# A change to a kernel

A Trainium2 kernel in raw Bass. Each change is traced through the code before it is run; then its result is given, and at the end why.

## The inputs

From the reference program:

~~~python
D_MODEL = 1024
BATCH = 1
SEQ = 256
DEPTH = 2
H_A = 8
DH_A = 128
D_CQ = 256
ROT_A = DH_A // 4
H_IDX = 8
D_IDX = 64
ROT_IDX = D_IDX // 4
TOPK_MAX = 256
Q_BLOCK = 128
ROPE_THETA = 500000.0
MAX_POS_OFFSET = 1024
N_R = 64
H_R = D_MODEL // N_R
D_R = H_R * N_R
LORA_W = 64
LORA_A = 64
LORA_V = 32
LORA_G = 128
GN_EPS = 64e-5
D_FF = ((8 * D_MODEL // 3 + 127) // 128) * 128
CONV_W = 3
LN_EPS = 1e-5
ATT_SIZES = (D_CQ, DH_A, DH_A, D_IDX, H_IDX)
RWKV_SIZES = (D_R, D_R, D_R, LORA_W, LORA_A, LORA_G)
N_ATT = sum(ATT_SIZES)
N_GATE = 2 * D_MODEL
N_RWKV = sum(RWKV_SIZES)
N_IN0 = N_ATT + N_GATE + N_RWKV
N_IN = N_IN0 + LORA_V
kernel_name = 'hybrid_dsa_rwkv7_deepnorm_trunk'
~~~

The reference program's inputs, by name, type and shape:

~~~text
x: float32 [1, 256, 1024]
positions: int32 [1, 256]
w_in0: float32 [1024, 5960]
w_in_rest: float32 [1, 1024, 5992]
b_gate: float32 [2, 2048]
g_cq: float32 [2, 256]
w_uq: float32 [2, 256, 1024]
w_iq: float32 [2, 256, 512]
g_ik: float32 [2, 64]
b_ik: float32 [2, 64]
w_oa: float32 [2, 1024, 1024]
mu_rwkv: float32 [2, 3328]
mu_vres: float32 [1, 32]
w0: float32 [2, 1024]
w2: float32 [2, 64, 1024]
a0: float32 [2, 1024]
a2: float32 [2, 64, 1024]
v0: float32 [1, 1024]
v2: float32 [1, 32, 1024]
g2: float32 [2, 128, 1024]
k_k: float32 [2, 1024]
k_a: float32 [2, 1024]
r_k: float32 [2, 16, 64]
g_lnx: float32 [2, 1024]
b_lnx: float32 [2, 1024]
w_ob: float32 [2, 1024, 1024]
w_out: float32 [2, 1024, 1024]
ln1_g: float32 [2, 1024]
ln1_b: float32 [2, 1024]
w_up: float32 [2, 1024, 5632]
conv_w: float32 [2, 3, 2816]
conv_b: float32 [2, 2816]
w_down: float32 [2, 2816, 1024]
ln2_g: float32 [2, 1024]
ln2_b: float32 [2, 1024]
~~~

## The kernel

This version passes the check below. Parts that the changes do not touch are left out, as marked.

~~~python
import math
from contextlib import ExitStack
import numpy as np
# ... lines 4 to 9 stand in the diff
ACT = mybir.ActivationFunctionType
AX = mybir.AxisListType.X
P = 128
D = 1024
T = 256
DEPTH = 2
TT = T // P
KB = D // P
ALPHA = (2 * DEPTH) ** 0.25
H_A, DH_A, D_CQ, ROT_A = 8, 128, 256, 32
# ... lines 20 to 25 left out
D_FF = ((8 * D // 3 + 127) // 128) * 128
FB = D_FF // P
N_ATT = D_CQ + 2 * DH_A + D_IDX + H_IDX
N_GATE = 2 * D
# ... lines 30 to 34 left out
CH = 64
NCH = T // CH
GROUPS = 4
GB = KB // GROUPS
NU = GB * NCH
NEG = -1e30
TAKEN = -3e38
RING = 4
def stream_order(layer):
# ... lines 44 to 50 left out
    s += [("oa", i) for i in range(KB)] + [("ob", i) for i in range(KB)] + [("out", i) for i in range(KB)]
    for i in range(FB):
        s += [("up", i), ("up", FB + i)]
    s += [("down", i) for i in range(FB)]
    return s
def rkv_slots(g):
# ... lines 57 to 62 stand in the diff
NCPAR = sum(w for _, w in CPAR)
DPAR = [("omu", 27), ("hw0", 8), ("ha0", 8), ("hv0", 8), ("hgate", 16), ("hka", 8), ("omhka", 8)]
DPAR_AT = {n: sum(w for _, w in DPAR[:i]) for i, (n, _) in enumerate(DPAR)}
# ... lines 66 to 71 left out
class Steps:
    def __init__(self, sem, names):
        self.sem, self.names, self.value, self.next = sem, names, {}, 0
# ... lines 75 to 77 left out
    def __call__(self, r, name):
        return self.sem, self.value[r, name]
    def inc(self, r, name):
        self.next += 1
        assert self.value[r, name] == self.next, (r, name, self.value[r, name], self.next)
        return self.sem, 1
def trunk(nc, x_in, pos_in, stream, lora_in, cpar_in, rpar_in, const_in, masks_in, out):
    ctx = ExitStack()
# ... lines 86 to 91 stand in the diff
        def bank(n):
            return ps[:, n, :]
        def units(n):
            return ps[:, n:n + 2, :].rearrange("p k (u s) -> p (k u) s", s=P)
        def unit64(n):
            return ps[:, n, :].rearrange("p (u s) -> p u s", s=CH)
        def tok(n):
# ... lines 99 to 108 stand in the diff
        lora = sb("lora", [P, 3, T])
        cpar = sb("cpar", [P, DEPTH, NCPAR])
        dpar = sb("dpar", [P, NDPAR])
        const = sb("const", [P, NCONST])
        masks = sb("masks", [P, 2, LEVELS, CH], U32)
# ... lines 114 to 126 left out
        pT = scratch[:, 768:1536].rearrange("p (a n) -> p a n", a=2)
        sines = sb("sines", [P, 2, TT, NFR])
        ang = sb("ang", [P, 3, TT, NFR])
# ... lines 130 to 151 stand in the diff
        pend = sb("pend", [P, 2, GB, NCH])
        yt = sb("yt", [P, NU, CH])
        sq = W
        bv = sb("bv", [P, GB, T])
        ssm, rn, rnT = sb("ssm", [P, 8]), sb("rn", [P, 8]), sb("rnT", [8, P])
# ... lines 157 to 165 stand in the diff
        def by_unit(t):
            return t.rearrange("p b (c s) -> p (b c) s", s=CH)
        def vs(r):
            g = r % GROUPS
            return v_first[:, GB * g:GB * g + GB, :] if r < GROUPS else vs_own[:, :, :]
# ... lines 171 to 183 left out
        landed = [sem(f"slot{i}_landed") for i in range(RING)]
        slot_used = sem("slot_used")
        inputs_in = sem("inputs_in")
        lora_landed = sem("lora_landed")
        rows_landed = sem("rows_landed")
        stored = sem("stored")
        zeroed = sem("zeroed")
        tables_dve = sem("tables_dve")
        kid_half = sem("kid_half")
        tables = sem("tables")
        def used(l, kind, i):
            return slot_used, SLOT_AT[l, kind, i] + 1
        def pair_slots(n):
            kind, i = n
            return {"lora": [("lora", 0), ("lora", 1)], "vres": [("vres", 0)],
                    "rkv": [("rkv", 8 * (i % 3) + GB * (i // 3) + b) for b in range(GB)],
                    "gate": [("gate", 2 * i), ("gate", 2 * i + 1)],
                    "oa": [("oa", 2 * i), ("oa", 2 * i + 1)], "ob": [("ob", 2 * i), ("ob", 2 * i + 1)],
                    "up": [("up", i), ("up", FB + i)]}[kind]
        pairs = []
        for l in L2:
            seen = []
            for s in stream_order(l):
                kind, i = s
                n = {"lora": ("lora", 0), "vres": ("vres", 0), "rkv": ("rkv", i % 8 // 2 * 3 + i // 8),
                     "gate": ("gate", i // 2), "oa": ("oa", i // 2), "ob": ("ob", i // 2),
                     "up": ("up", i % FB)}.get(kind)
                if n and n not in seen:
                    seen.append(n)
            pairs += [(l, n) for n in seen]
        pair_at = {n: d for d, n in enumerate(pairs)}
        def pair_done(l, n):
# ... lines 216 to 232 stand in the diff
        dve_x = by_layer("dve_x", [f"mix{i}" for i in range(4)]
                         + sum([[f"{w}add", f"{w}st", f"{w}mv", f"{w}c", f"{w}n"] for w in "AB"], []))
        act_lora = by_layer("act_lora", ["tanh"])
        pool_x = by_layer("pool_x", ["Aeps", "A", "Beps", "B"])
        pe_att = by_layer("pe_att", ["cqT", "kT", "qiT", "qT"] + [f"s{i}" for i in range(6)]
# ... lines 238 to 249 left out
        pe_prep = Steps(sem("pe_prep"), [["zw", "za"] + (["zv"] if r >= GROUPS else []) + ["ss", "rnT", "rnx"]
                                         for r in range(R)])
        act_prep = Steps(sem("act_prep"), [["kk2", "thw", "tha", "P", "Pp", "iP", "kt"]
                                           + (["thv"] if r >= GROUPS else []) for r in range(R)])
        dve_prep = Steps(sem("dve_prep"), [["s", "cum", "cp", "pend", "ss", "rnT"]
# ... lines 255 to 269 left out
        dve_y = by_round("dve_y", ["m", "m2", "yc", "v8", "yr", "yb1", "yb"])
# ... lines 271 to 274 left out
        def _(sp):
            sp.dma_start(x_tok[:, :, :], x_in.rearrange("(a p) d -> p a d", p=P)).then_inc(inputs_in, 16)
            sp.dma_start(const[:, :], const_in).then_inc(inputs_in, 16)
            for n in range(RING):
                sp.dma_start(ring[:, n, :], stream[n]).then_inc(landed[n], 16)
# ... lines 280 to 293 stand in the diff
        @block.gpsimd
        def _(pool):
            def zero_bd(l):
# ... lines 297 to 303 stand in the diff
                for t in again:
                    last = pool.memset(t[:, :, :], 0.0)
                last.then_inc(zeroed, 1)
# ... lines 307 to 314 left out
            def norm_rows(l, w):
# ... lines 316 to 318 left out
                else:
                    pool.wait_ge(*dve_x(l, "An"))
# ... lines 321 to 324 left out
            def norm_rsqrt(l, w):
                pool.wait_ge(*dve_x(l, f"{w}mv"))
# ... lines 327 to 338 left out
            for l in L2:
# ... lines 340 to 348 left out
                pool.tensor_tensor(small[:, 8:12], small[:, 4:8], half[:, 0:4], ALU.pow
                                   ).then_inc(*pool_att.inc(l, "rs"))
                head_norm(GROUPS * l)
                for g in range(GROUPS):
                    r = GROUPS * l + g
                    pool.wait_ge(*dve_prep(r, "arc"))
# ... lines 355 to 358 left out
                    for name, dst, j, h in steps:
                        pool.tensor_copy(dst[q64(h), :, q64(h)], arc[q64(h), :, j, :]).then_inc(*pool_bd.inc(r, name))
# ... lines 361 to 363 left out
                    pool.wait_ge(*dve_y(r, "v8"))
# ... lines 365 to 374 left out
        def _(pe):
            def slot(l, kind, i):
                n = SLOT_AT[l, kind, i]
                pe.wait_ge(landed[n % RING], 16 * (n // RING + 1))
                return ring[:, n % RING, :]
            def pair_pieces(l, n, rhs):
                d = pair_at[l, n]
                dst = tok(d % 2)
                def piece(b, name, k0):
                    if b == 0 and k0 == 0 and d >= 2:
                        pe.wait_ge(*pair_free(*pairs[d - 2]))
                    w = slot(l, *name)
                    for kb in range(k0, k0 + 4):
                        mm = pe.matmul(dst[:, b, :], w[:, kb * P:kb * P + P], rhs[:, kb, :],
                                       start=(kb == 0), stop=(kb == KB - 1))
                    if k0:
                        mm.then_inc(slot_used, 1)
                return [lambda b=b, name=name, k0=k0: piece(b, name, k0)
                        for b, name in enumerate(pair_slots(n)) for k0 in (0, 4)]
# ... lines 394 to 403 stand in the diff
                                              x_tok[:, t, (2 * i + b) * P:(2 * i + b + 1) * P], ident)
                    mm.then_inc(*pe_x.inc(l, f"{w}{i}"))
            def prep_1(r):
                l, g = divmod(r, GROUPS)
                if g == 0:
                    pe.wait_ge(*act_lora(l, "tanh"))
# ... lines 410 to 421 left out
            def prep_2(r):
# ... lines 423 to 430 left out
                pe.wait_ge(*act_prep(r, "tha"))
# ... lines 432 to 437 left out
            def prep_3(r):
                pe.wait_ge(*pool_prep(r, "rn"))
                pe.transpose(bank(7)[0:8, 128:256], rn[:, :], ident).then_inc(*pe_prep.inc(r, "rnT"))
# ... lines 441 to 449 left out
            def y_back(r):
                pe.wait_ge(*dve_y(r, "yr"))
                if (r + 1) % GROUPS:
                    pe.wait_ge(*dve_prep(r + 1, "kkn"))
# ... lines 454 to 592 left out
            for l in L2:
# ... lines 594 to 597 left out
                for c in range(5):
                    w = slot(l, "att", c)
                    n = min(P, N_ATT - c * P)
                    for t in range(TT):
                        dst = bank(2 + t)[:, c * P:c * P + n] if c < 4 else bank(4)[:, t * P:t * P + n]
# ... lines 603 to 635 left out
                mm.then_inc(slot_used, 1)
                for j in range(2):
# ... lines 638 to 644 left out
                    mm.then_inc(slot_used, 1)
# ... lines 646 to 665 left out
                r0 = GROUPS * l
                for p in (prep_1, prep_2, prep_3, prep_4):
                    p(r0)
                for g in range(GROUPS):
# ... lines 670 to 675 left out
                    gate = sum([pair_pieces(l, ("gate", 2 * g + i), xT) for i in range(2)], [])
# ... lines 677 to 683 left out
                    gaps[11].append(lambda: att_values(l, g))
                    def fill(n):
                        for p in gaps[n]:
# ... lines 687 to 714 stand in the diff
                act.wait_ge(*pair_done(l, n))
                src = tok(pair_at[l, n] % 2)
                for b, m in enumerate(blocks):
                    last = act.activation(dst[:, b, :], src[:, b, :], ACT.Identity, scale=dp("omu", m))
                last.then_inc(*act_dense.inc(l, n))
            def rkv(l, g, t):
# ... lines 721 to 724 left out
                dst = [rs[:, :, :], ks[:, :, :], vs(r)][t]
                shift_scaled(l, ("rkv", 3 * g + t), dst, [8 * t + GB * g + b for b in range(GB)])
            def gate(l, i):
                act.wait_ge(*pair_done(l, ("gate", i)))
                src = tok(pair_at[l, ("gate", i)] % 2)
                for b in range(2):
                    last = act.activation(gates[:, 2 * i + b, :], src[:, b, :], ACT.Tanh, scale=0.5,
                                          bias=dp("hgate", 2 * i + b))
                last.then_inc(*act_dense.inc(l, ("gate", i)))
# ... lines 734 to 740 stand in the diff
                if r:
                    act.wait_ge(*pe_wkv(r - 1, "bonus"))
                for b in range(GB):
                    last = act.activation(tmp[:, b, :], ks[:, b, :], ACT.Square, scale=cp(l, "k_k", GB * g + b))
                last.then_inc(*act_prep.inc(r, "kk2"))
            def prep_tanh(r, what, bias, dst, src):
                g = r % GROUPS
                act.wait_ge(*pe_prep(r, {"thw": "zw", "tha": "za", "thv": "zv"}[what]))
# ... lines 749 to 751 left out
            def prep_exp(r):
                g = r % GROUPS
                act.wait_ge(*dve_prep(r, "cp"))
                act.activation(flat(dA), flat(dB), ACT.Exp, scale=-DECAY).then_inc(*act_prep.inc(r, "P"))
                act.activation(flat(dC), flat(dC), ACT.Exp, scale=-DECAY).then_inc(*act_prep.inc(r, "Pp"))
                act.activation(flat(dB), flat(dB), ACT.Exp, scale=DECAY).then_inc(*act_prep.inc(r, "iP"))
                act.wait_ge(*pe_prep(r, "ss"))
                act.wait_ge(*act_prep(r, "tha"))
# ... lines 760 to 777 left out
            def att_pT(l, g):
                act.wait_ge(*pe_att(l, f"pT{g}"))
                act.copy(pT, ps[:, 6:8, 0:384]).then_inc(*act_att.inc(l, f"pT{g}"))
            def att_o(l, g):
                act.wait_ge(*pe_att(l, f"o{g}"))
                act.copy(oT[:, 2 * g:2 * g + 2, :], tok(6)).then_inc(*act_att.inc(l, f"o{g}"))
            def levels(r, lev):
                act.wait_ge(*pe_wkv(r, f"W{lev}"))
# ... lines 786 to 788 left out
                act.copy(W_bd[q64(0), :, q64(0)], unit64(2)[q64(0)]).then_inc(*act_wkv.inc(r, f"W{lev}"))
# ... lines 790 to 796 left out
            for l in L2:
                r0 = GROUPS * l
                xT_out(l, "T")
                act.wait_ge(*used(l, "att", 4))
# ... lines 801 to 845 left out
                for i in range(6):
# ... lines 847 to 849 left out
                    act.activation(rel[:, i % 2, :], bank(2 + i % 2), ACT.Relu).then_inc(*act_att.inc(l, f"s{i}"))
# ... lines 851 to 856 left out
                for g in range(GROUPS):
# ... lines 858 to 864 left out
                    act.copy(X[:, :, :], stack.unsqueeze(1).broadcast_to([P, NU, CH])).then_inc(*act_wkv.inc(r, "reset"))
                    act.wait_ge(*(dve_prep(r, "v") if l else dve_dense(l, ("rkv", 3 * g + 2))))
# ... lines 867 to 870 left out
                    act.copy(Vc[:, :, :], unit64(7)).then_inc(*act_wkv.inc(r, "Vc"))
# ... lines 872 to 882 left out
                    if g:
                        act.wait_ge(*dve_y(r - 1, "yb"))
                    act.copy(gT[:, :, :], tok(7)).then_inc(*act_wkv.inc(r, "g"))
# ... lines 886 to 908 left out
                    if nxt and l:
                        prep_tanh(r + 1, "thv", "hv0", kkn, 6)
                    z_out(r, 2)
                    z_out(r, 3)
                    gate(l, 2 * g + 1)
                    act.wait_ge(*pe_wkv(r, f"y{NCH - 1}"))
# ... lines 915 to 922 stand in the diff
                    n = ("up", i)
# ... lines 924 to 934 stand in the diff
                dve.wait_ge(*act_dense(l, n))
                src = tok(pair_at[l, n] % 2)
                for b, m in enumerate(blocks):
                    last = dve.scalar_tensor_tensor(out=dst[:, b, 1:T], in0=src[:, b, 0:T - 1], scalar=cp(l, "mu", m),
                                                    in1=dst[:, b, 1:T], op0=ALU.mult, op1=ALU.add)
                last.then_inc(*dve_dense.inc(l, n))
            def rkv(l, g, t):
                dst = [rs[:, :, :], ks[:, :, :], vs(GROUPS * l + g)][t]
# ... lines 943 to 957 left out
            def prep_decay(r):
# ... lines 959 to 961 left out
                dve.tensor_scalar(flat(dA), flat(dA), 0.5, 0.5, ALU.mult, ALU.add).then_inc(*dve_prep.inc(r, "s"))
                dve.wait_ge(*dve_prep(r, "s"))
                dve.tensor_tensor_scan(flat(dB), C["scan"], flat(dA), 0.0, ALU.mult, ALU.add).then_inc(*dve_prep.inc(r, "cum"))
                dve.wait_ge(*dve_prep(r, "cum"))
                dve.tensor_tensor(flat(dC), flat(dB), flat(dA), ALU.subtract).then_inc(*dve_prep.inc(r, "cp"))
            def prep_sum(r):
                dve.wait_ge(*act_prep(r, "P"))
                dve.tensor_copy(pend[:, r % 2, :, :], dA[:, :, CH - 1::CH]).then_inc(*dve_prep.inc(r, "pend"))
                dve.wait_ge(*pe_prep(r, "ss"))
                dve.tensor_scalar(ssm[:, :], bank(7)[:, 0:8], 1e-24, None, ALU.max).then_inc(*dve_prep.inc(r, "ss"))
            def prep_rn(r):
                dve.wait_ge(*pe_prep(r, "rnT"))
                dve.tensor_copy(rnT[:, :], bank(7)[0:8, 128:256]).then_inc(*dve_prep.inc(r, "rnT"))
# ... lines 975 to 991 left out
            def prep_rest(r):
# ... lines 993 to 997 left out
                last.then_inc(*dve_prep.inc(r, "kkn"))
                dve.wait_ge(*act_prep(r, "kt"))
                dve.wait_ge(*dve_prep(r, "kkn"))
                dve.tensor_tensor(flat(ks), flat(ks), flat(tmp), ALU.mult).then_inc(*dve_prep.inc(r, "k2"))
                dve.scalar_tensor_tensor(out=flat(tha), in0=flat(tha), scalar=1.0, in1=flat(kkn), op0=ALU.add, op1=ALU.mult
                                         ).then_inc(*dve_prep.inc(r, "kb"))
# ... lines 1004 to 1049 left out
            def level(r, lev):
                dve.wait_ge(*act_wkv(r, f"W{lev}"))
                dve.tensor_copy(W_bd[q64(1), :, q64(1)], unit64(2)[q64(1)]).then_inc(*dve_wkv.inc(r, f"W{lev}"))
                if lev < LEVELS - 1:
                    dve.wait_ge(*pe_wkv(r, f"XW{lev}"))
                    dve.copy_predicated(X[:, :, :], mask_of(1, lev), unit64(3)).then_inc(*dve_wkv.inc(r, f"X{lev}"))
# ... lines 1056 to 1060 left out
                last.then_inc(*dve_wkv.inc(r, f"Y{lev}"))
            def chunk(r, c):
# ... lines 1063 to 1065 left out
                if c < NCH - 1:
                    src = two(4)
                    dve.wait_ge(*pe_wkv(r, f"S{c}"))
                    if c:
# ... lines 1070 to 1072 left out
                        src = Sa[:, :, :]
                    dve.tensor_tensor(S[:, c % 2, :, :], src, pend[:, r % 2, :, c:c + 1].broadcast_to([P, GB, CH]), ALU.mult
                                      ).then_inc(*dve_wkv.inc(r, f"S{c}"))
            def y_center(r):
                dve.wait_ge(*act_y(r, "y"))
                dve.tensor_reduce(g8[:, 0, :], yt[:, :, :], AX, ALU.add).then_inc(*dve_y.inc(r, "m"))
                dve.wait_ge(*dve_y(r, "m"))
                dve.tensor_scalar(g8[:, 1, :], g8[:, 0, :], -1.0 / N_R, None, ALU.mult).then_inc(*dve_y.inc(r, "m2"))
                dve.wait_ge(*dve_y(r, "m2"))
                dve.tensor_tensor(yt[:, :, :], yt[:, :, :], g8[:, 1, :].unsqueeze(2).broadcast_to([P, NU, CH]), ALU.add
                                  ).then_inc(*dve_y.inc(r, "yc"))
            def y_var(r):
                dve.wait_ge(*act_y(r, "sq"))
                dve.tensor_reduce(g8[:, 2, :], sq[:, :, :], AX, ALU.add).then_inc(*dve_y.inc(r, "v8"))
            def y_scale(r):
# ... lines 1088 to 1091 left out
                last.then_inc(*dve_y.inc(r, "yr"))
            def y_out(r):
                g = r % GROUPS
                dve.wait_ge(*act_y(r, "yn"))
                dve.tensor_tensor(flat(yt), flat(yt), flat(bv), ALU.add).then_inc(*dve_y.inc(r, "yb1"))
                dve.wait_ge(*dve_y(r, "yb1"))
                dve.tensor_tensor(flat2(yb[:, GB * g:GB * g + GB, :]), flat(yt), flat(gT), ALU.mult
                                  ).then_inc(*dve_y.inc(r, "yb"))
            def bonus(r):
                dve.wait_ge(*pe_wkv(r, "bonus"))
                dve.tensor_tensor(flat(bv), bank(6), flat2(vs(r)), ALU.mult).then_inc(*dve_wkv.inc(r, "bv"))
# ... lines 1103 to 1117 left out
            def att_norm(l, g):
                dve.wait_ge(*act_att(l, f"e{g}"))
                dve.reciprocal(small[:, 40:44], small[:, 36:40]).then_inc(*dve_att.inc(l, f"rc{g}"))
                dve.wait_ge(*dve_att(l, f"rc{g}"))
                for j in range(4):
# ... lines 1123 to 1128 stand in the diff
                dve.wait_ge(*used(l, kind, n - 1))
                dve.wait_ge(*act_x(l, f"{w}ax"))
                for t in range(TT):
                    for j in range(2):
                        c = slice(512 * j, 512 * j + 512)
                        last = dve.scalar_tensor_tensor(out=x_tok[:, t, c], in0=bank(2 + 2 * t + j), scalar=s,
                                                        in1=x_tok[:, t, c], op0=ALU.mult, op1=ALU.add)
                last.then_inc(*dve_x.inc(l, f"{w}add"))
                dve.wait_ge(*dve_x(l, f"{w}add"))
# ... lines 1138 to 1140 left out
                last.then_inc(*dve_x.inc(l, f"{w}st"))
                dve.wait_ge(*dve_x(l, f"{w}st"))
                for t in range(TT):
                    last = dve.bn_aggr(ln[:, t, 12:14], ln[:, t, 0:12])
                last.then_inc(*dve_x.inc(l, f"{w}mv"))
                dve.wait_ge(*dve_x(l, f"{w}mv"))
# ... lines 1147 to 1150 left out
                last.then_inc(*dve_x.inc(l, f"{w}c"))
                dve.wait_ge(*dve_x(l, f"{w}c"))
# ... lines 1153 to 1156 left out
                last.then_inc(*dve_x.inc(l, f"{w}n"))
# ... lines 1158 to 1172 left out
            dve.tensor_scalar(a1, a1, magic, None, ALU.subtract).then_inc(tables_dve, 1)
# ... lines 1174 to 1182 left out
            for l in L2:
                r0 = GROUPS * l
                if l:
                    dve.wait_ge(*act_dense(l - 1, ("gate", 7)))
# ... lines 1187 to 1246 left out
                for i in range(6):
# ... lines 1248 to 1250 left out
                    for j, h in enumerate(heads):
                        wi = p_tok[:, t, C_IW + h:C_IW + h + 1]
                        src = rel[:, i % 2, j * n:j * n + n]
# ... lines 1254 to 1284 left out
                for g in range(GROUPS):
# ... lines 1286 to 1315 left out
                    if nxt:
                        prep_rest(r + 1)
                    y_center(r)
# ... lines 1319 to 1333 stand in the diff
                                             op1=ALU.mult).then_inc(*dve_dense.inc(l, ("ob", i)))
# ... lines 1335 to 1341 stand in the diff
                    src = tok(pair_at[l, n] % 2)
                    for k in (1, 2):
                        dve.wait_ge(*(act_dense(l, n) if k == 1 else dve_dense(l, (n, "conv1"))))
# ... lines 1345 to 1356 stand in the diff
    w = np.pad(w, ((0, 0), (0, n - w.shape[1])))
    return w.reshape(KB, P, n // P, P).transpose(2, 1, 0, 3).reshape(n // P, P, D)
def _rows(w):
# ... lines 1360 to 1388 left out
def kernel(**inputs):
# ... lines 1390 to 1392 left out
    stream = []
# ... lines 1394 to 1396 left out
    for l in range(DEPTH):
        w_in = a["w_in0"] if l == 0 else a["w_in_rest"][l - 1]
        rw = w_in[:, N_ATT + N_GATE:N_IN0]
        parts = {"att": _blocks(w_in[:, :N_ATT]), "gate": _blocks(w_in[:, N_ATT:N_ATT + N_GATE]),
# ... lines 1401 to 1425 left out
        args.append(nc.dram_tensor(name, v.shape, mybir.dt.from_np(v.dtype), kind="ExternalInput").ap())
# ... lines 1427 to 1430 left out
~~~

## The check

Each version is built for the chip and then run in the instruction-level simulator with its race detector on. The run must end, and the outputs must be finite and agree with the reference within bounds. A version can fail by a data race, a semaphore race, a deadlock, NaN or inf, wrong values, a read of memory that it has not written, or a refusal by the build. The simulator fills memory that was never written with NaN and refuses most reads of bytes that still belong to an earlier tile.

## Change 1, to the kernel above

~~~diff
--- before.py
+++ after.py
@@ -4,6 +4,7 @@
 import concourse.bass as bass
 from concourse import mybir
 F32 = mybir.dt.float32
+F32R = mybir.dt.float32r
 I32 = mybir.dt.int32
 U32 = mybir.dt.uint32
 ALU = mybir.AluOpType
@@ -57,6 +58,10 @@
     return [("rkv", 8 * t + GB * g + b) for t in range(3) for b in range(GB)]
 SLOTS = [(l, *s) for l in range(DEPTH) for s in stream_order(l)]
 SLOT_AT = {s: n for n, s in enumerate(SLOTS)}
+SPLIT = ("oa", "ob", "out", "up", "down")
+SPLITS = [s for s in SLOTS if s[1] in SPLIT]
+SPLIT_AT = {s: m for m, s in enumerate(SPLITS)}
+NS = 4
 CPAR = [("b_gate", 16), ("mu", 27), ("w0", 8), ("a0", 8), ("v0", 8), ("k_k", 8), ("k_a", 8), ("r_k", 8),
         ("g_lnx", 8), ("b_lnx", 8), ("g_cq", 2), ("conv_w", 3 * FB), ("conv_b", FB)]
 CPAR_AT = {n: sum(w for _, w in CPAR[:i]) for i, (n, _) in enumerate(CPAR)}
@@ -86,6 +91,12 @@
     with ctx:
         def sb(name, shape, dt=F32):
             return ctx.enter_context(nc.sbuf_tensor(name, shape, dt))
+        rounded = {}
+        def sb_or_parts(name, shape):
+            with nc.sbuf_tensor(f"{name}_r", shape, F32R) as t:
+                pass
+            rounded[name] = t
+            return sb(name, shape)
         def sem(name):
             return ctx.enter_context(nc.semaphore(name))
         ps = ctx.enter_context(nc.psum_tensor("ps", [P, 8, 512], F32))
@@ -99,10 +110,10 @@
             return ps[:, n, :].rearrange("p (b t) -> p b t", t=T)
         ring = sb("ring", [P, RING, D])
         x_tok = sb("x_tok", [P, TT, D])
-        xT = sb("xT", [P, KB, T])
-        gates = sb("gates", [P, 2 * KB, T])
-        yb = sb("yb", [P, KB, T])
-        oT = sb("oT", [P, H_A, T])
+        xT = sb_or_parts("xT", [P, KB, T])
+        gates = sb_or_parts("gates", [P, 2 * KB, T])
+        yb = sb_or_parts("yb", [P, KB, T])
+        oT = sb_or_parts("oT", [P, H_A, T])
         qT = oT
         v_first = sb("v_first", [P, KB, T])
         lora_w = sb("lora_w", [P, 3, D])
@@ -130,22 +141,25 @@
         pos = sb("pos", [P, TT], I32)
         posf = sb("posf", [P, TT])
         ln = sb("ln", [P, TT, 24])
-        rs, ks, vs_own = sb("rs", [P, GB, T]), sb("ks", [P, GB, T]), sb("vs", [P, GB, T])
-        dA, dB, dC = sb("dA", [P, GB, T]), sb("dB", [P, GB, T]), sb("dC", [P, GB, T])
-        tha, tmp, kkn = sb("tha", [P, GB, T]), sb("tmp", [P, GB, T]), sb("kkn", [P, GB, T])
+        rs_ks, vs_dC = sb_or_parts("rs_ks", [P, 2, GB, T]), sb_or_parts("vs_dC", [P, 2, GB, T])
+        tha_kkn, X_Y = sb_or_parts("tha_kkn", [P, 2, GB, T]), sb_or_parts("X_Y", [P, 2, NU, CH])
+        rs, ks = rs_ks[:, 0, :, :], rs_ks[:, 1, :, :]
+        vs_own, dC = vs_dC[:, 0, :, :], vs_dC[:, 1, :, :]
+        tha, kkn = tha_kkn[:, 0, :, :], tha_kkn[:, 1, :, :]
+        dA, dB, tmp = sb("dA", [P, GB, T]), sb("dB", [P, GB, T]), sb("tmp", [P, GB, T])
         gT = sb("gT", [P, GB, T])
-        arc = sb("arc", [P, NU, 2, CH])
+        arc = sb_or_parts("arc", [P, NU, 2, CH])
         qiT = arc[:, :, :, :].rearrange("p (h a) b s -> p h (a b s)", h=4)
         vtmp = scratch[:, 1024:1536]
-        a_bd, r_bd = sb("a_bd", [P, NU, P]), sb("r_bd", [P, NU, P])
-        b_bd, k_bd, v_bd = sb("b_bd", [P, NU, P]), sb("k_bd", [P, NU, P]), sb("v_bd", [P, NU, P])
+        a_bd, r_bd = sb_or_parts("a_bd", [P, NU, P]), sb_or_parts("r_bd", [P, NU, P])
+        b_bd, k_bd, v_bd = sb_or_parts("b_bd", [P, NU, P]), sb_or_parts("k_bd", [P, NU, P]), sb("v_bd", [P, NU, P])
         W_bd = k_bd
         kt_bd = v_bd
-        nT_bd, ak_bd = sb("nT_bd", [P, NU, P]), sb("ak_bd", [P, NU, P])
-        rb_bd, rk_bd = sb("rb_bd", [P, NU, P]), sb("rk_bd", [P, NU, P])
+        nT_bd, ak_bd = sb_or_parts("nT_bd", [P, NU, P]), sb_or_parts("ak_bd", [P, NU, P])
+        rb_bd, rk_bd = sb_or_parts("rb_bd", [P, NU, P]), sb_or_parts("rk_bd", [P, NU, P])
         bt_bd = sb("bt_bd", [P, NU, P])
-        Y_bd, y_bd = sb("Y_bd", [P, NU, P]), sb("y_bd", [P, NU, P])
-        X, Y, W = sb("X", [P, NU, CH]), sb("Y", [P, NU, CH]), sb("W", [P, NU, CH])
+        Y_bd, y_bd = sb_or_parts("Y_bd", [P, NU, P]), sb("y_bd", [P, NU, P])
+        X, Y, W = X_Y[:, 0, :, :], X_Y[:, 1, :, :], sb("W", [P, NU, CH])
         Vc = sb("Vc", [P, NU, CH])
         Zs, Qs, S = sb("Zs", [P, GB, CH]), sb("Qs", [P, GB, CH]), sb("S", [P, 2, GB, CH])
         Sa = sb("Sa", [P, GB, CH])
@@ -157,9 +171,26 @@
         g8 = sb("g8", [P, 5, NU])
         q_tok = [gates[:, 4 * j:4 * j + 4, :].rearrange("p (a b) s -> p a (b s)", a=TT) for j in range(2)]
         lnrow = [bt_bd[:, :, :].rearrange("p u s -> p (u s)"), v_bd[:, :, :].rearrange("p u s -> p (u s)")]
-        hid_parts = [a_bd, r_bd, b_bd, k_bd, nT_bd, ak_bd]
-        def hid(i):
-            return hid_parts[i // 4][:, 2 * (i % 4):2 * (i % 4) + 2, :].rearrange("p a b -> p (a b)")
+        def words(name):
+            t = rounded[name]
+            if len(t.shape) == 3:
+                return t[:, :, :].rearrange("p a b -> p (a b)")
+            return t[:, :, :, :].rearrange("p a b c -> p (a b c)")
+        def f32(parts):
+            return parts.bitcast(F32)
+        w_hi = [words(t) for t in ("rb_bd", "rk_bd", "Y_bd", "arc")]
+        w_lo = [words(t) for t in ("rs_ks", "vs_dC", "tha_kkn", "X_Y")]
+        o_hi = [words(t) for t in ("a_bd", "r_bd")]
+        yb_hi = [words(t) for t in ("b_bd", "k_bd")]
+        mix_hi = [rounded["gates"][:, KB + i, :] for i in range(KB)]
+        mix_lo = [rounded["gates"][:, i, :] for i in range(KB)]
+        xT_hi, xT_lo = rounded["xT"], rounded["oT"]
+        hid_hi = [words(t)[:, T * i:T * i + T] for t in ("a_bd", "r_bd", "b_bd", "k_bd", "nT_bd", "ak_bd") for i in range(4)]
+        hid_lo = ([rounded["gates"][:, i, :] for i in range(2 * KB)] + [rounded["yb"][:, i, :] for i in range(KB)])
+        def block_of(t, i):
+            return t[i // 4][:, T * (i % 4):T * (i % 4) + T]
+        def four(t, k):
+            return t[:, 4 * k:4 * k + 4, :].rearrange("p a b -> p (a b)")
         conv = [dA, dB]
         def flat(t):
             return t[:, :, :].rearrange("p a b -> p (a b)")
@@ -216,17 +247,23 @@
             return used(l, *pair_slots(n)[-1])
         shifted = ("lora", "vres", "rkv")
         act_dense = Steps(sem("act_dense"), [sum([[n] if n[0] in shifted + ("gate",) else
-                                                  [n, (n, "tanh")] if n[0] == "up" else []
+                                                  [n, (n, "tanh"), (n, "hi")] if n[0] == "up" else []
                                                   for k, n in pairs if k == l], []) for l in L2])
         dve_dense = Steps(sem("dve_dense"), [sum([[n] if n[0] in shifted + ("oa", "ob") else
-                                                  [(n, "conv1"), (n, "conv"), (n, "silu"), n] if n[0] == "up" else []
+                                                  [(n, "conv1"), (n, "conv"), (n, "silu"), (n, "whole"), n] if n[0] == "up" else []
                                                   for k, n in pairs if k == l], []) for l in L2])
         def pair_free(l, n):
-            return act_dense(l, n) if n[0] == "gate" else dve_dense(l, n)
+            return act_dense(l, n) if n[0] == "gate" else dve_dense(l, (n, "whole") if n[0] == "up" else n)
         def by_layer(name, steps):
             return Steps(sem(name), [steps] * DEPTH)
         def by_round(name, steps):
             return Steps(sem(name), [steps] * R)
+        per_layer = len(SPLITS) // DEPTH
+        act_split = by_layer("act_split", list(range(per_layer)))
+        dve_split = by_layer("dve_split", list(range(per_layer)))
+        parts = ["o", "yb"] + [f"mix{i}" for i in range(4)]
+        act_parts = by_layer("act_parts", parts)
+        dve_parts = by_layer("dve_parts", parts + [f"x{i}" for i in range(4)])
         pe_x = by_layer("pe_x", [f"T{i}" for i in range(4)] + [f"U{i}" for i in range(4)])
         act_x = by_layer("act_x", [f"T{i}" for i in range(4)] + ["Aax"] + [f"U{i}" for i in range(4)] + ["Bax"])
         dve_par = by_layer("dve_par", ["dpar", "lsig"])
@@ -280,14 +317,27 @@
             sp.dma_start(pos[:, :], pos_in).then_inc(inputs_in, 16)
             sp.dma_start(flat(cpar), cpar_in).then_inc(inputs_in, 16)
             sp.dma_start(masks[:, :, :, :].rearrange("p a l c -> p (a l c)"), masks_in).then_inc(inputs_in, 16)
-            with sp.Fori(1, len(SLOTS) // RING) as i:
-                for n in range(RING):
-                    sp.wait_ge(slot_used, i * RING + (n + 1 - RING))
-                    sp.dma_start(ring[:, n, :], stream[bass.ds(i * RING + n, 1)].rearrange("a p d -> p (a d)")
-                                 ).then_inc(landed[n], 16)
-            for n in range(len(SLOTS) // RING * RING, len(SLOTS)):
-                sp.wait_ge(slot_used, n + 1 - RING)
-                sp.dma_start(ring[:, n % RING, :], stream[n]).then_inc(landed[n % RING], 16)
+            def refill(n, k, wait, value):
+                sp.wait_ge(wait, value)
+                src = stream[n] if isinstance(n, int) else stream[bass.ds(n, 1)].rearrange("a p d -> p (a d)")
+                sp.dma_start(ring[:, k, :], src).then_inc(landed[k], 16)
+            n = RING
+            while n < len(SLOTS):
+                split = SLOTS[n - RING] in SPLIT_AT
+                end = n
+                while end < len(SLOTS) and (SLOTS[end - RING] in SPLIT_AT) == split:
+                    end += 1
+                wait = dve_split.sem if split else slot_used
+                less = n - SPLIT_AT[SLOTS[n - RING]] - 1 if split else RING - 1
+                first, last = -(-n // RING), end // RING
+                for m in range(n, first * RING):
+                    refill(m, m % RING, wait, m - less)
+                with sp.Fori(first, last) as i:
+                    for k in range(RING):
+                        refill(i * RING + k, k, wait, i * RING + (k - less))
+                for m in range(last * RING, end):
+                    refill(m, m % RING, wait, m - less)
+                n = end
             sp.wait_ge(*dve_x(DEPTH - 1, "Bn"))
             sp.dma_start(out.rearrange("(a p) d -> p a d", p=P), x_tok[:, :, :]).then_inc(stored, 16)
             sp.wait_ge(stored, 16)
@@ -297,7 +347,7 @@
                 again = [a_bd, r_bd, b_bd, k_bd, v_bd, nT_bd, ak_bd, y_bd]
                 if l:
                     pool.wait_ge(*dve_x(l - 1, "Bn"))
-                    again = [a_bd, r_bd, b_bd, k_bd, v_bd, nT_bd, ak_bd]
+                    again = [a_bd, r_bd, b_bd, k_bd, v_bd, nT_bd, ak_bd, rb_bd, rk_bd, Y_bd]
                 else:
                     pool.memset(kiT[:, :, :], 0.0)
                     again += [rb_bd, rk_bd, Y_bd]
@@ -394,10 +444,28 @@
             def pair(l, n, rhs):
                 for p in pair_pieces(l, n, rhs):
                     p()
+            def slot_parts(l, kind, i):
+                m = SPLIT_AT[l, kind, i]
+                pe.wait_ge(*dve_split(l, m % per_layer))
+                return w_hi[m % NS], w_lo[m % NS]
+            def product(dst, left, right, start, stop):
+                (lh, ll), (rh, rl) = left, right
+                pe.matmul(dst, lh, rh, start=start, stop=False)
+                pe.matmul(dst, lh, rl, start=False, stop=False)
+                return pe.matmul(dst, ll, rh, start=False, stop=stop)
+            def split_pair(l, n, rhs):
+                d = pair_at[l, n]
+                pe.wait_ge(*pair_free(*pairs[d - 2]))
+                for b, name in enumerate(pair_slots(n)):
+                    w = slot_parts(l, *name)
+                    for kb in range(KB):
+                        mm = product(tok(d % 2)[:, b, :], [x[:, kb * P:kb * P + P] for x in w], rhs(kb),
+                                     kb == 0, kb == KB - 1)
+                    mm.then_inc(slot_used, 1)
             def transposed_x(l, w):
                 for i in range(4):
                     if i >= 2:
-                        pe.wait_ge(*act_x(l, f"{w}{i - 2}"))
+                        pe.wait_ge(*(act_x(l, f"T{i - 2}") if w == "T" else dve_parts(l, f"x{i - 2}")))
                     for b in range(2):
                         for t in range(TT):
                             mm = pe.transpose(tok(i % 2)[:, b, t * P:t * P + P],
@@ -687,28 +755,33 @@
                             if p:
                                 p()
                     wkv(r0 + g, fill)
+                pe.wait_ge(*dve_parts(l, "o"))
+                split_pair(l, ("oa", 0), lambda kb: (block_of(o_hi, kb), rounded["oT"][:, kb, :]))
+                split_pair(l, ("oa", 1), lambda kb: (block_of(o_hi, kb), rounded["oT"][:, kb, :]))
                 y_back(r0 + GROUPS - 1)
+                for i in (2, 3):
+                    split_pair(l, ("oa", i), lambda kb: (block_of(o_hi, kb), rounded["oT"][:, kb, :]))
+                pe.wait_ge(*dve_parts(l, "yb"))
                 for i in range(4):
-                    pair(l, ("oa", i), oT)
-                pe.wait_ge(*dve_y(r0 + GROUPS - 1, "yb"))
-                for i in range(4):
-                    pair(l, ("ob", i), yb)
+                    split_pair(l, ("ob", i), lambda kb: (block_of(yb_hi, kb), rounded["yb"][:, kb, :]))
                 def token_major(kind, n, lhs, wait):
                     for i in range(n):
-                        w = slot(l, kind, i)
+                        w = slot_parts(l, kind, i)
                         wait(i)
                         for t in range(TT):
                             for j in range(2):
-                                mm = pe.matmul(bank(2 + 2 * t + j), lhs(i)[:, t * P:t * P + P], w[:, j * 512:j * 512 + 512],
-                                               start=(i == 0), stop=(i == n - 1))
+                                mm = product(bank(2 + 2 * t + j), [x[:, t * P:t * P + P] for x in lhs(i)],
+                                             [x[:, j * 512:j * 512 + 512] for x in w], i == 0, i == n - 1)
                         mm.then_inc(slot_used, 1)
-                token_major("out", KB, lambda i: gates[:, i, :], lambda i: pe.wait_ge(*dve_x(l, f"mix{i // 2}")))
+                token_major("out", KB, lambda i: (mix_hi[i], mix_lo[i]),
+                            lambda i: pe.wait_ge(*dve_parts(l, f"mix{i // 2}")))
                 pe.wait_ge(*dve_x(l, "An"))
                 transposed_x(l, "U")
-                pe.wait_ge(*act_x(l, "U3"))
+                pe.wait_ge(*dve_parts(l, "x3"))
                 for i in range(FB):
-                    pair(l, ("up", i), xT)
-                token_major("down", FB, hid, lambda i: pe.wait_ge(*dve_dense(l, ("up", i))))
+                    split_pair(l, ("up", i), lambda kb: (xT_hi[:, kb, :], xT_lo[:, kb, :]))
+                token_major("down", FB, lambda i: (hid_hi[i], hid_lo[i]),
+                            lambda i: pe.wait_ge(*dve_dense(l, ("up", i))))
         @block.scalar
         def _(act):
             def shift_scaled(l, n, dst, blocks):
@@ -734,7 +807,18 @@
             def xT_out(l, w):
                 for i in range(4):
                     act.wait_ge(*pe_x(l, f"{w}{i}"))
-                    act.copy(xT[:, 2 * i:2 * i + 2, :], tok(i % 2)).then_inc(*act_x.inc(l, f"{w}{i}"))
+                    dst = xT if w == "T" else xT_hi
+                    act.copy(dst[:, 2 * i:2 * i + 2, :], tok(i % 2)).then_inc(*act_x.inc(l, f"{w}{i}"))
+            def split_hi(l, m):
+                k = l * per_layer + m
+                n = SLOT_AT[SPLITS[k]]
+                act.wait_ge(landed[n % RING], 16 * (n // RING + 1))
+                if m >= NS:
+                    act.wait_ge(*used(*SPLITS[k - NS]))
+                act.copy(w_hi[k % NS], ring[:, n % RING, :]).then_inc(*act_split.inc(l, m))
+            def splits_up_to(l, end):
+                for m in range(act_split.next - l * per_layer, min(end, per_layer)):
+                    split_hi(l, m)
             def prep_kk(r):
                 l, g = divmod(r, GROUPS)
                 act.wait_ge(*dve_dense(l, ("rkv", 3 * g + 1)))
@@ -915,8 +999,24 @@
                     act.copy(yt[:, :, :], unit64(5)).then_inc(*act_y.inc(r, "y"))
                     act.wait_ge(*dve_y(r, "yc"))
                     act.activation(sq[:, :, :], yt[:, :, :], ACT.Square).then_inc(*act_y.inc(r, "sq"))
+                for k in range(2):
+                    last = act.copy(o_hi[k], four(oT, k))
+                last.then_inc(*act_parts.inc(l, "o"))
+                splits_up_to(l, NS)
                 y_norm(r0 + GROUPS - 1)
+                act.wait_ge(*dve_y(r0 + GROUPS - 1, "yb"))
+                for k in range(2):
+                    last = act.copy(yb_hi[k], four(yb, k))
+                last.then_inc(*act_parts.inc(l, "yb"))
+                for i in range(4):
+                    splits_up_to(l, 2 * i + 2 + NS)
+                for i in range(4):
+                    splits_up_to(l, KB + 2 * i + 2 + NS)
+                    act.wait_ge(*dve_x(l, f"mix{i}"))
+                    act.copy(rounded["gates"][:, KB + 2 * i:KB + 2 * i + 2, :], gates[:, 2 * i:2 * i + 2, :]
+                             ).then_inc(*act_parts.inc(l, f"mix{i}"))
                 act.mul(flat(x_tok), flat(x_tok), ALPHA).then_inc(*act_x.inc(l, "Aax"))
+                splits_up_to(l, 3 * KB + NS)
                 xT_out(l, "U")
                 act.mul(flat(x_tok), flat(x_tok), ALPHA).then_inc(*act_x.inc(l, "Bax"))
                 for i in range(FB):
@@ -924,11 +1024,16 @@
                     act.wait_ge(*pair_done(l, n))
                     if i >= 2:
                         act.wait_ge(*dve_dense(l, ("up", i - 2)))
-                    c = conv[i % 2][:, 0, :]
+                    c, th = conv[i % 2][:, 0, :], conv[i % 2][:, 1, :]
                     act.activation(c, tok(pair_at[l, n] % 2)[:, 0, :], ACT.Identity, scale=cp(l, "conv_w", 2 * FB + i),
                                    bias=cp(l, "conv_b", i)).then_inc(*act_dense.inc(l, n))
+                    splits_up_to(l, 3 * KB + 2 * i + 1 + NS)
                     act.wait_ge(*dve_dense(l, (n, "conv")))
-                    act.activation(conv[i % 2][:, 1, :], c, ACT.Tanh, scale=0.5).then_inc(*act_dense.inc(l, (n, "tanh")))
+                    act.activation(th, c, ACT.Tanh, scale=0.5).then_inc(*act_dense.inc(l, (n, "tanh")))
+                    splits_up_to(l, 3 * KB + 2 * i + 2 + NS)
+                    act.wait_ge(*dve_dense(l, (n, "whole")))
+                    act.copy(hid_hi[i], th).then_inc(*act_dense.inc(l, (n, "hi")))
+                splits_up_to(l, per_layer)
         @block.vector
         def _(dve):
             def shift_add(l, n, dst, blocks):
@@ -1123,6 +1228,19 @@
                     a, n = (j * T, T) if j < 2 else (2 * T + (j - 2) * P, P)
                     last = dve.tensor_scalar(lg[:, a:a + n], lg[:, a:a + n], small[:, 40 + j:41 + j], None, ALU.mult)
                 last.then_inc(*dve_att.inc(l, f"pn{g}"))
+            def splits_up_to(l, end):
+                for m in range(dve_split.next - l * per_layer, min(end, per_layer)):
+                    k = l * per_layer + m
+                    n = SLOT_AT[SPLITS[k]]
+                    dve.wait_ge(*act_split(l, m))
+                    dve.tensor_tensor(w_lo[k % NS], ring[:, n % RING, :], f32(w_hi[k % NS]), ALU.subtract
+                                      ).then_inc(*dve_split.inc(l, m))
+            def mix_rest(l, i):
+                dve.wait_ge(*act_parts(l, f"mix{i}"))
+                parts = rounded["gates"]
+                dve.tensor_tensor(parts[:, 2 * i:2 * i + 2, :], gates[:, 2 * i:2 * i + 2, :],
+                                  f32(parts[:, KB + 2 * i:KB + 2 * i + 2, :]), ALU.subtract
+                                  ).then_inc(*dve_parts.inc(l, f"mix{i}"))
             def layer_norm(l, w, kind, n):
                 s = 0.5 if w == "A" else 1.0
                 i = 2 * l + "AB".index(w)
@@ -1319,15 +1437,27 @@
                     if nxt:
                         prep_bonus(r + 1)
                     y_var(r)
+                dve.wait_ge(*act_parts(l, "o"))
+                for k in range(2):
+                    last = dve.tensor_tensor(four(rounded["oT"], k), four(oT, k), f32(o_hi[k]), ALU.subtract)
+                last.then_inc(*dve_parts.inc(l, "o"))
+                splits_up_to(l, 2)
                 y_scale(r0 + GROUPS - 1)
+                splits_up_to(l, NS)
                 y_out(r0 + GROUPS - 1)
+                dve.wait_ge(*act_parts(l, "yb"))
+                for k in range(2):
+                    last = dve.tensor_tensor(four(rounded["yb"], k), four(yb, k), f32(yb_hi[k]), ALU.subtract)
+                last.then_inc(*dve_parts.inc(l, "yb"))
                 for i in range(4):
+                    splits_up_to(l, 2 * i + 2 + NS)
                     dve.wait_ge(*pair_done(l, ("oa", i)))
                     dve.wait_ge(*act_dense(l, ("gate", 7)))
                     dst = flat2(gates[:, 2 * i:2 * i + 2, :])
                     dve.scalar_tensor_tensor(out=dst, in0=dst, scalar=1.0, in1=bank(pair_at[l, ("oa", i)] % 2), op0=ALU.add,
                                              op1=ALU.mult).then_inc(*dve_dense.inc(l, ("oa", i)))
                 for i in range(4):
+                    splits_up_to(l, KB + 2 * i + 2 + NS)
                     dve.wait_ge(*pair_done(l, ("ob", i)))
                     dst = flat2(gates[:, KB + 2 * i:KB + 2 * i + 2, :])
                     dve.scalar_tensor_tensor(out=dst, in0=dst, scalar=1.0, in1=bank(pair_at[l, ("ob", i)] % 2), op0=ALU.add,
@@ -1335,7 +1465,15 @@
                     dve.wait_ge(*dve_dense(l, ("ob", i)))
                     a = flat2(gates[:, 2 * i:2 * i + 2, :])
                     dve.tensor_tensor(a, a, dst, ALU.add).then_inc(*dve_x.inc(l, f"mix{i}"))
+                    if i:
+                        mix_rest(l, i - 1)
+                mix_rest(l, 3)
+                splits_up_to(l, 3 * KB + NS)
                 layer_norm(l, "A", "out", KB)
+                for i in range(4):
+                    dve.wait_ge(*act_x(l, f"U{i}"))
+                    dve.tensor_tensor(xT_lo[:, 2 * i:2 * i + 2, :], tok(i % 2), f32(xT_hi[:, 2 * i:2 * i + 2, :]), ALU.subtract
+                                      ).then_inc(*dve_parts.inc(l, f"x{i}"))
                 for i in range(FB):
                     n = ("up", i)
                     c, th = conv[i % 2][:, 0, :], conv[i % 2][:, 1, :]
@@ -1345,12 +1483,17 @@
                         dve.scalar_tensor_tensor(out=c[:, k:T], in0=src[:, 0, 0:T - k], scalar=cp(l, "conv_w", (2 - k) * FB + i),
                                                  in1=c[:, k:T], op0=ALU.mult, op1=ALU.add
                                                  ).then_inc(*dve_dense.inc(l, (n, "conv1" if k == 1 else "conv")))
+                    splits_up_to(l, 3 * KB + 2 * i + 1 + NS)
                     dve.wait_ge(*act_dense(l, (n, "tanh")))
                     dve.scalar_tensor_tensor(out=c, in0=th, scalar=1.0, in1=c, op0=ALU.add, op1=ALU.mult
                                              ).then_inc(*dve_dense.inc(l, (n, "silu")))
                     dve.wait_ge(*dve_dense(l, (n, "silu")))
-                    dve.scalar_tensor_tensor(out=hid(i), in0=c, scalar=0.5, in1=src[:, 1, :], op0=ALU.mult, op1=ALU.mult
-                                             ).then_inc(*dve_dense.inc(l, n))
+                    dve.scalar_tensor_tensor(out=th, in0=c, scalar=0.5, in1=src[:, 1, :], op0=ALU.mult, op1=ALU.mult
+                                             ).then_inc(*dve_dense.inc(l, (n, "whole")))
+                    splits_up_to(l, 3 * KB + 2 * i + 2 + NS)
+                    dve.wait_ge(*act_dense(l, (n, "hi")))
+                    dve.tensor_tensor(hid_lo[i], th, f32(hid_hi[i]), ALU.subtract).then_inc(*dve_dense.inc(l, n))
+                splits_up_to(l, per_layer)
                 layer_norm(l, "B", "down", FB)
 def _blocks(w):
     n = -(-w.shape[1] // P) * P
~~~

### Trace

1. Hunks in order.
- `F32R` is added. `SPLIT`, `SPLITS`, `SPLIT_AT` and `NS = 4` number the oa, ob, out, up and down slots.
- `sb_or_parts` opens an F32R tensor, closes it, then allocates the F32 tensor of the same size. It is used for xT, gates, yb, oT, arc, most `_bd` tensors and the merged pairs rs_ks, vs_dC, tha_kkn, X_Y.
- Views: `w_hi`, `w_lo`, `o_hi`, `yb_hi`, `mix_*`, `xT_*`, `hid_*`.
- Step lists gain "hi" and "whole"; new semaphores are act_split, dve_split, act_parts, dve_parts.
- SP refills by runs of split and unsplit slots. Pool rezeroes rb_bd, rk_bd, Y_bd.
- PE gets `product`, `split_pair`, a new oa/y_back order and new waits. ACT gets rounded copies, DVE the remainders.

2. Shapes. FB = 22, NU = 2·4 = 8, so `[P, NU, P]` is 1024 words. arc is 8·2·64 = 1024, rs_ks 2·2·256 = 1024, X_Y 2·8·64 = 1024. Each holds one `[P, D]` ring slot. `hid_hi` has 6·4 = 24 blocks and `hid_lo` 16 + 8 = 24, against 22 needed. Merging and twins add no bytes, since each twin is closed before its F32 tensor is opened. Whether both get one address rests on the allocator, which is not printed. Every rounded operand is written through its twin before PE reads it through the same twin, so even separate addresses would leave those values defined.

3. Operand legality. Matmul operands are F32R on both sides, 128 stationary columns and 256 or 512 moving ones, output within one 2 KiB bank. They are written by `act.copy(w_hi...)` and `dve.tensor_tensor(w_lo...)` in F32R, so the rounding producer exists. DVE subtracts have at most one PSUM input (`tok(i % 2)` for xT_lo; in "whole" only `src[:, 1, :]`). `product` starts on the first of three matmuls and stops on the last. In `split_pair`, b = 0 completes before b = 1 starts in that bank, so the second start's clearing of bits, which the Trainium skill's PSUM page gives as bank-wide, harms no open group. Closed.

4. SP refill. Does each slot wait for its last reader? For split, `less = n - SPLIT_AT[...] - 1`, so trip m waits for dve_split ≥ SPLIT_AT(slot m−4) + 1, precisely that slot's remainder. DVE waits act_split first, so ACT's read is done too. For unsplit, less = 3 and the wait is m−3 on slot_used, as before. With first = ⌈n/4⌉ and last = end//4, head, Fori and tail cover n..end−1 once each. Two increments of one `landed` cannot overlap: DMA n+4 follows dve_split of n, which follows ACT's landed wait. Closed.

5. Ring indices. Per layer 8+8+8+44+22 = 90 splits. ACT and DVE use k = 90l + m; PE uses `m % NS` with the global SPLIT_AT. In layer 1, k = 90 gives buffer 2 on all three. PE waits dve_split(l, m % 90). For m ≥ 4 ACT waits `used(*SPLITS[k - NS])`, PE's end of that buffer; DVE's w_lo write inherits it through act_split. Closed.

6. First four splits overwrite WKV buffers without that wait. ACT has passed `act.wait_ge(*pe_wkv(r, f"y{NCH - 1}"))` and "yc" in the last round. The chunk products reading rb_bd, rk_bd and Y_bd, and the pool copies of arc that feed them, lie behind y3. DVE got past `act_y(r, "y")`, so X_Y, rs_ks, tha_kkn and vs_dC are free; `bonus` reads vs in the round. The bodies of wkv are partly left out; the printed waits show no later reader.

7. oT. ACT copies oT to a_bd and r_bd. ACT's own oT write precedes its "y" copy in a strict FIFO, and "yc" on DVE waits "y"; the last increment therefore stands behind the oT write. DVE waits act_parts "o", writes remainders over oT in place with identical patterns, and PE waits dve_parts "o".

8. Does the new order of y_back deadlock? PE does oa0 and oa1 (m 0..3), then y_back. ACT issues m 0..3 before `y_norm`, which waits y_back. DVE does m 0,1, then y_scale ("yr"), m 2,3, then y_out, which waits "yn". PE's oa1 therefore has m 2,3 before y_out blocks. y_back needs "yr", already issued. No cycle.

9. oa and ob lead. DVE trip i of oa first does splits below 2i+6; m = 2i+5 needs slot 2i+1 used, which is oa i finished. oa2 needs m 4,5 (trip 0) and oa0 drained (trip 0). ob trip 0: below 14, m = 13 needs slot 9, ob0, which needs m 8,9 (oa trips 2 and 3), yb parts and oa2. Last, i = 3: below 20, m = 19 needs slot 15, ob3, whose splits came at trip 1. ACT's ob trip 1 splits stand behind mix0, which DVE trip 0 makes. No circle.

10. mix. ob's product sits in gates[KB+…]; ACT overwrites it after `dve_x mix{i}`, the step that read it. DVE then subtracts in place, and PE waits dve_parts. Splits below 28: m = 27 needs slot 23, the last out, whose parts DVE finished in `mix_rest(l, 3)`. Closed before layer_norm A, which waits the same slot.

11. x transposes. PE trip 2 rewrites bank 0 after dve_parts x0; DVE read it after act_x U0, so the three engines never share the bank. xT_lo lies on oT, whose PE reads ended before "out". Up waits x3.

12. up loop. After ACT's Identity on pair i: splits below 2i+29, m = 2i+28 needs the first up slot, done by `pair_done`. After tanh: below 2i+30. At i = 21 the limit is 72, so down 0..3 are ready; the rest run under `splits_up_to(l, per_layer)` while PE does down. Increment order matches the lists: n, tanh, hi and conv1, conv, silu, whole, n. th is rewritten by DVE after "silu" finished reading it; ACT reads it after "whole"; th's next tanh at i+2 waits dve_dense up i. PE frees the bank on "whole", its last PSUM read. Closed.

13. hid areas. a_bd and r_bd ended with oa, b_bd and k_bd with ob; gates ended with out, before An; yb ended with ob. All precede the first hid write.

14. Layer 1. Off-diagonals of rb_bd, rk_bd and Y_bd were spoilt by weights; `again` rezeroes them after Bn, which waits down's last slot. DVE and ACT write into them again only after waiting `zeroed`. xT, oT, gates and arc are rewritten only downstream of Bn. Closed.

15. Values. hi·hi + hi·lo + lo·hi drops only lo·lo, so precision should stay near fp32.

16. No fault stands. The riskiest access is the first-split write of rb_bd and arc over WKV data, closed by ACT's wait on `pe_wkv(r, f"y{NCH - 1}")`. What remains is the builder's treatment of closed F32R twins, which the page cannot settle. The forecast is a pass.

Verdict before the run: it passes the check (chance of passing: 82 in 100).

### Result

The version passed the check.

## Why change 1 passed

A near version failed with a data race:

~~~text
PsumBankConflict: PSUM bank conflict (core 0): Activation READ(ps) and the earlier PE WRITE(ps) both use PSUM bank 1, partitions 0-31, and nothing orders them: the earlier instruction is PE instruction #2014 and engine Activation is only synchronized with PE instructions through #2012.
Prior Instruction I-2881 :  PE Matmult out=[dt.float32@ps_set+512:[[4096, 128], [1, 256]]] in=[dt.float32r@oT_r_set:[[2048, 128], [1, 256]], dt.float32r@rb_bd_r_set:[[1024, 128], [1, 128]]] start_tensor_calc=False stop_tensor_calc=False tile_size=(128, 128) tile_position=(0, 0) 
[cut]
~~~

From that version to this one:

~~~diff
--- before.py
+++ after.py
@@ -454,5 +454,5 @@
                 pe.matmul(dst, lh, rl, start=False, stop=False)
                 return pe.matmul(dst, ll, rh, start=False, stop=stop)
-            def split_pair(l, n, rhs, wait=None):
+            def split_pair(l, n, rhs):
                 d = pair_at[l, n]
                 pe.wait_ge(*pair_free(*pairs[d - 2]))
@@ -460,6 +460,4 @@
                     w = slot_parts(l, *name)
                     for kb in range(KB):
-                        if wait and b == 0:
-                            wait(kb)
                         mm = product(tok(d % 2)[:, b, :], [x[:, kb * P:kb * P + P] for x in w], rhs(kb),
                                      kb == 0, kb == KB - 1)
@@ -780,7 +778,7 @@
                 pe.wait_ge(*dve_x(l, "An"))
                 transposed_x(l, "U")
+                pe.wait_ge(*dve_parts(l, "x3"))
                 for i in range(FB):
-                    split_pair(l, ("up", i), lambda kb: (xT_hi[:, kb, :], xT_lo[:, kb, :]),
-                               (lambda kb: pe.wait_ge(*dve_parts(l, f"x{kb // 2}"))) if i == 0 else None)
+                    split_pair(l, ("up", i), lambda kb: (xT_hi[:, kb, :], xT_lo[:, kb, :]))
                 token_major("down", FB, lambda i: (hid_hi[i], hid_lo[i]),
                             lambda i: pe.wait_ge(*dve_dense(l, ("up", i))))
~~~

The easiest place to break is the first up product after the transposes. In layer 0, counting one lora, 12 rkv, 8 gate, 4 oa and 4 ob pairs, ("up", 0) has index 29, so it writes `tok(1)`, bank 1. Bank 1 also holds the last transposes, U3, which ACT copies to `xT_hi` and DVE reads for `xT_lo`. `pair_free(*pairs[d - 2])` covers only an ob pair. `pe.wait_ge(*dve_parts(l, "x3"))` before the up loop puts PE behind DVE's x3 step, which itself waits `act_x(l, f"U{i}")`, so both readers of bank 1 are done.

The near version waited `x{kb // 2}` per block instead, so kb = 0 needed only x0. PE could then write bank 1 while ACT's U3 copy was still to come. The message fits: the matmul reads `oT_r_set` and `rb_bd_r_set` (up 0 is split 24, and 24 % 4 = 0) at offset 512, and Activation is synchronized only through PE #2012. Numbered so, #2012 would be the last U3 transpose and #2014 the second product; that ACT's read is the U3 copy is likely, not named. The PSUM page of the Trainium skill and the message agree: two engines on one bank and quadrant must be ordered.

The trace in hindsight. The forecast was right. Step 11 decided it, since it found that up waits x3, but it named only bank 0's reuse and not that up 0 starts in bank 1 over U3. One number in step 9 is false: "needs m 8,9 (oa trips 2 and 3)". Oa trip i covers m = 2i+4 and 2i+5, so trip 2 alone gives 8 and 9; trip 3 gives 10 and 11. Steps 6, 7, 8 and 14 lean partly on left-out lines. The pass settles, for the simulator, the doubts about wkv's last readers and the F32R twins; the chip was not run.

To carry over. When a product reuses a PSUM bank that earlier transposes filled, check that its first write waits for the last reader of that bank, not only for the operand block it needs.
